# A change to a kernel

A Trainium2 kernel in Tile for eight cores. Each change is traced through the code before it is run; then its result is given, and at the end why.

## The inputs

From the reference program:

~~~python
D_MODEL = 1024
BATCH = 1
SEQ = 512
DEPTH = 2
HG_HEADS = 4
HG_DIM = 64
HG_WIDTH = HG_HEADS * HG_DIM
HG_CHUNK = 64
ATT_HEADS = 4
ATT_DIM = 64
ATT_WIDTH = ATT_HEADS * ATT_DIM
IDX_HEADS = 8
IDX_DIM = 64
TOPK_MAX = 256
Q_BLOCK = 128
ROPE_THETA = 10000.0
SSM_HEADS = 8
SSM_HEADDIM = 64
SSM_WIDTH = SSM_HEADS * SSM_HEADDIM
SSM_GROUPS = 2
SSM_STATE = 128
SSM_CONV = 4
SSM_CHUNK = 128
CONV_CH = SSM_WIDTH + 2 * SSM_GROUPS * SSM_STATE
MIX_WIDTH = HG_WIDTH + ATT_WIDTH + SSM_WIDTH
IN_SPLITS = (HG_WIDTH, HG_WIDTH, HG_WIDTH, HG_WIDTH,
             ATT_WIDTH, ATT_DIM, ATT_DIM, IDX_HEADS * IDX_DIM, IDX_DIM, IDX_HEADS,
             SSM_WIDTH, CONV_CH, SSM_HEADS)
IN_WIDTH = (4 * HG_WIDTH + ATT_WIDTH + 2 * ATT_DIM + IDX_HEADS * IDX_DIM + IDX_DIM + IDX_HEADS
            + SSM_WIDTH + CONV_CH + SSM_HEADS)
D_FF = 2816
EPS = 1e-6
NEG_BIG = -1e30
kernel_name = "hybrid_hgrn2_dsa_ssd_macaron_adaln"
~~~

The reference program's inputs, by name, type and shape, before any split over the cores:

~~~text
x: bfloat16 [1, 512, 1024]
c: bfloat16 [1, 1024]
w_ada: bfloat16 [2, 1024, 9216]
b_ada: bfloat16 [2, 9216]
norm_g: bfloat16 [2, 3, 1024]
w_ffn_gu: bfloat16 [2, 2, 1024, 5632]
w_ffn_down: bfloat16 [2, 2, 2816, 1024]
w_in: bfloat16 [2, 1024, 3536]
w_out: bfloat16 [2, 1024, 1024]
lb_logits: bfloat16 [2, 256]
hg_norm_g: bfloat16 [2, 256]
idx_k_norm_g: bfloat16 [2, 64]
idx_k_norm_b: bfloat16 [2, 64]
conv_w: bfloat16 [2, 4, 1024]
conv_b: bfloat16 [2, 1024]
dt_bias: bfloat16 [2, 8]
a_log: bfloat16 [2, 8]
d_skip: bfloat16 [2, 8]
ssm_norm_g: bfloat16 [2, 512]
final_norm_g: bfloat16 [1024]
~~~

## The kernel

This version passes the check below. Parts that the changes do not touch are left out, as marked.

~~~python
import numpy as np
import ml_dtypes
import concourse.bass as bass
from concourse import mybir
BF = mybir.dt.bfloat16
F32 = mybir.dt.float32
U16 = mybir.dt.uint16
AF = mybir.ActivationFunctionType
OP = mybir.AluOpType
AX = mybir.AxisListType
ET = mybir.EngineType
D = 1024
NT = 512
R = 8
TO = 64
DFF = 2816
FL = 352
MT = ((0, 128), (128, 128), (256, 96))
EPS = 1e-6
NEG = -1e30
NIT = 8
STOP = 9
LEVELS = (64, 32, 16, 8, 4, 2, 1)
GRP = [list(range(8))]
def input_shard_spec():
    m = ("core_a", "core_b", "hbm")
    return {
        "x": (None, m, None),
        "c": (None, m),
        "w_ada": (None, m, None),
        "w_ffn_down": (None, None, m, None),
    }
def _consts():
# ... lines 34 to 36 left out
    def add(name, a):
        nonlocal off
        full = np.zeros((128, a.shape[1]), np.float32)
        full[: a.shape[0]] = a
        cols[name] = (off, a.shape[1])
        parts.append(full)
        off += a.shape[1]
    i128 = np.eye(128, dtype=np.float32)
# ... lines 45 to 70 left out
    add("i2", np.tile(np.eye(64, dtype=np.float32), (2, 2)))
# ... lines 72 to 82 left out
    for L in LEVELS:
        same = (s // (2 * L)) == (t // (2 * L))
        sr = (s // L) % 2 == 1
        tr = (t // L) % 2 == 1
        add_cl.append(same & ((tr & sr & (s <= t)) | (~tr & ~sr & (s > t))))
    add_cl.append(s <= t)
    cl = np.stack(add_cl, 1).astype(np.float32).astype(ml_dtypes.bfloat16)
    masks = np.zeros((128, 5, 128), np.uint16)
    for n, L in enumerate(LEVELS):
        same = (s // (2 * L)) == (t // (2 * L))
        masks[:, max(0, n - 2), :] |= (same & ((s // L) % 2 == 0) & ((t // L) % 2 == 1)).astype(np.uint16)
    inv = 1.0 / (10000.0 ** (np.arange(0, 64, 2, dtype=np.float32) / 64))
    ang = inv[:, None].astype(np.float32) * np.arange(NT, dtype=np.float32)[None, :]
    rope = np.stack([np.tile(np.cos(ang), (4, 1)), np.tile(np.sin(ang), (4, 1))], 1).astype(np.float32)
    tt = np.arange(NT)[:, None]
    ss = np.arange(NT)[None, :]
    cneg = np.where(ss <= tt, 0.0, NEG).astype(np.float32).astype(ml_dtypes.bfloat16)
    return cols, blob, masks, rope, cneg, cl
def kernel(tc, ins, outs):
    nc = tc.nc
    V, S, P, T, Q = nc.vector, nc.scalar, nc.gpsimd, nc.tensor, nc.sync
    cols, blob, masks_np, rope_np, cneg_np, cl_np = _consts()
    d_blob = nc.inline_tensor(blob, name="c_blob")
    d_masks = nc.inline_tensor(masks_np, name="c_masks")
    d_rope = nc.inline_tensor(rope_np, name="c_rope")
    d_cl = nc.inline_tensor(cl_np, name="c_cl")
    d_cneg = nc.inline_tensor(cneg_np, name="c_cneg")
    pid = nc.sync.partition_id()
    hd = pid // 2
    gr = pid // 4
    from contextlib import ExitStack
    es = ExitStack()
    with es, nc.allow_non_contiguous_dma("small loads"), nc.allow_low_precision("bf16 activations"):
        K = es.enter_context(tc.sbuf_pool(name="keep", bufs=1))
        W = es.enter_context(tc.sbuf_pool(name="wts", bufs=1))
        B2 = es.enter_context(tc.sbuf_pool(name="work2", bufs=2))
        B1 = es.enter_context(tc.sbuf_pool(name="work1", bufs=1))
        PS = es.enter_context(tc.psum_pool(name="ps", bufs=4))
        PSS = es.enter_context(tc.psum_pool(name="pss", bufs=1))
        PSN = es.enter_context(tc.psum_pool(name="psn", bufs=1))
        PS2 = es.enter_context(tc.psum_pool(name="ps2", bufs=1))
        def psum(shape=None, dt=F32):
            t = PS.tile([128, 512], F32, name="pst", tag="pst")
            return t
        gate = {"on": None}
        def ldma(out, in_):
            i = nc.sync.dma_start(out=out, in_=in_)
            if gate["on"] is not None:
                tc.add_manual_dep(
                    i.ins,
                    gate["on"].ins.name,
                    mybir.DependencyInfo(mybir.DependencyClass.Sync, mybir.DependencyReason.DATA),
                    reason="keeps the queue free for the exchanges",
                )
            return i
        xr = B1.tile([64, D], BF, name="xr", tag="t3")
        ldma(out=xr[:], in_=ins["x"][0, :, :])
        nfirst = 256
        cb = K.tile([128, cols["gt"][0] + 128], BF, name="cblob")
        ldma(out=cb[:, 0:nfirst], in_=d_blob[:, 0:nfirst])
        crow = K.tile([128, 1], BF, name="crow")
        ldma(out=crow[:], in_=ins["c"][0, :].unsqueeze(1))
        def load_ada(l, j):
            wa = B2.tile([128, 3072], BF, name="wada")
            ldma(out=wa[:], in_=ins["w_ada"][l, :, j * 3072 : (j + 1) * 3072])
            return wa
        wa0 = [load_ada(0, 0)]
        def C(name):
            if name == "triu":
                return C("tones")[:, 0:128]
            if name == "ones":
                return C("tones")[:, 128:256]
            o, n = cols[name]
            return cb[:, o : o + n]
        ident = C("ident")
        def load_gu(l, i):
            gu = B2.tile([128, 8, 2 * FL], BF, name="gu")
            src = ins["w_ffn_gu"][l, i].rearrange("(kt p) n -> p kt n", p=128)
            ldma(out=gu[:, :, 0:FL], in_=src[:, :, bass.ds(pid * FL, FL)])
            ldma(out=gu[:, :, FL : 2 * FL], in_=src[:, :, bass.ds(pid * FL + DFF, FL)])
            return gu
        def load_dn(l, i):
            dn = B2.tile([128, 3, D], BF, name="dn")
            sd = ins["w_ffn_down"][l, i]
            ldma(out=dn[:, 0:2, :], in_=sd[0:256, :].rearrange("(m p) n -> p m n", p=128))
            ldma(out=dn[0:96, 2, :], in_=sd[256:352, :])
            return dn
        def load_ffn(l, i):
            gu = load_gu(l, i)
            return gu, load_dn(l, i)
        def load_mix(l):
            w = ins["w_in"][l].rearrange("(kt p) n -> p kt n", p=128)
            wF = W.tile([128, 8, 640], BF, name="wF")
            wT = W.tile([128, 8, 98], BF, name="wT")
            wO = W.tile([128, 8, 1032], BF, name="wO")
            def ld(dst, o, n):
                ldma(out=dst, in_=w[:, :, bass.ds(o, n)])
            ld(wO[:, :, 0:256], 1024, 256)
            ld(wO[:, :, 256:768], 1408, 512)
            ld(wO[:, :, 768:776], 1984, 8)
            ld(wF[:, :, 128:192], 1280, 64)
            ld(wF[:, :, 192:256], 1920, 64)
            ld(wF[:, :, 0:64], hd * 64 + 256, 64)
            ld(wF[:, :, 64:128], hd * 64, 64)
            ld(wT[:, :, 0:32], pid * 32 + 512, 32)
            ld(wT[:, :, 32:96], 1344, 64)
            ld(wT[:, :, 96:97], pid + 3528, 1)
            mixrest[l] = (ld, wF, wO)
            return wF, wT, wO
        mixrest = {}
        def load_mix2(l):
            ld, wF, wO = mixrest[l]
            ld(wF[:, :, 256:320], pid * 64 + 2504, 64)
            ld(wF[:, :, 320:384], pid * 64 + 1992, 64)
            ld(wF[:, :, 384:512], gr * 128 + 3016, 128)
            ld(wF[:, :, 512:640], gr * 128 + 3272, 128)
            ld(wO[:, :, 776:1032], 768, 256)
        def load_out(l):
            woh = W.tile([96, 8, D], BF, name="woh")
            woa = W.tile([128, 2, D], BF, name="woa")
            wo = ins["w_out"][l]
            ldma(out=woh[64:96, :, :], in_=wo[0:256, :].rearrange("(r p) n -> p r n", p=32))
            ldma(out=woh[0:64, :, :], in_=wo[512:1024, :].rearrange("(r p) n -> p r n", p=64))
            ldma(out=woa[:], in_=wo[256:512, :].rearrange("(a p) n -> p a n", p=128))
            return woh, woa
        ffw = {}
        gu00 = load_gu(0, 0)
        st1 = K.tile([128, 128], BF, name="st1")
        ldma(out=st1[0:48, :], in_=ins["norm_g"].rearrange("l i (t p) -> (l i t) p", p=128))
        ldma(out=st1[48:56, :], in_=ins["final_norm_g"].rearrange("(t p) -> t p", p=128))
        stb = K.tile([72, 2, 128], BF, name="stb")
        ldma(out=stb[:], in_=ins["b_ada"].rearrange("l (t p) -> t l p", p=128))
        onesf = K.tile([128, 1], F32, name="onesf")
        V.memset(onesf[:], 1.0)
        ini = K.tile([128, 2], F32, name="ini")
        bisc = K.tile([128, NIT, 3], F32, name="bisc")
        for hf in range(2):
            rows = slice(64 * hf, 64 * hf + 64)
            for e in range(2):
                kv = 2 * e + hf + 1
                V.memset(ini[rows, e : e + 1], kv / 5.0)
                for it in range(NIT):
                    w0 = 0.2 ** (it + 1)
                    if e == 0:
                        P.memset(bisc[rows, it, 0:1], w0)
                    P.memset(bisc[rows, it, e + 1 : e + 2], kv * (w0 if it == NIT - 1 else w0 - w0 / 5))
        dgs = [K.tile([128, 4, 128], BF, name=f"dg{j}") for j in range(3)]
        dskd = K.tile([64, 64], BF, name="dskd")
        identf = K.tile([64, 64], F32, name="identf")
        V.tensor_copy(identf[:], ident[0:64, 0:64])
        epsc = K.tile([128, 1], F32, name="epsc")
        V.memset(epsc[:], EPS)
        def bc(ap, n):
            return ap.unsqueeze(2).to_broadcast([ap.shape[0], ap.shape[1], n])
        phase = {"set": None, "pre": None, "users": []}
        def dep(frm, to):
            tc.add_manual_dep(
                frm.ins, to.ins.name, mybir.DependencyInfo(mybir.DependencyClass.NoSync, mybir.DependencyReason.DATA), reason="act table"
            )
        def table(name):
            old = phase["users"]
            pre = S.preload_act_table_set(name)
            for u in old:
                dep(pre, u)
            phase.update(set=name, pre=pre, users=[])
        SETS = {
# ... lines 249 to 252 left out
        def act(out, in_, func, **kw):
            need = SETS.get(func)
            if need is not None:
                assert phase["set"] == need, (func, phase["set"])
            i = S.activation(out, in_, func, **kw)
            if need is not None:
                dep(i, phase["pre"])
                phase["users"].append(i)
            return i
        EXPSET = "natural_log_exp_and_others"
        SILUSET = "silu_and_others"
        def rsqrt(ps, parts, n, tag):
            t = B1.tile([128, n], F32, name=tag)
            act(t[parts, :], ps, AF.Ln, bias=epsc[parts, :])
            act(t[parts, :], t[parts, :], AF.Exp, scale=-0.5)
            return t
        xT = K.tile([128, 8, TO], F32, name="xT")
        lastpe = [None]
        def keep_warm(n, src=None):
            p = PS2.tile([128, 1024], F32, name="ps2")
            for k in range(n):
                dep(T.matmul(p[:, 0:512], ident, C("tones") if src is None else src, start=True, stop=True), lastpe[0])
        def rstd_of_x():
            sq = B1.tile([128, 8, TO], BF, name="sq")
            for hf in range(2):
                act(sq[:, 4 * hf : 4 * hf + 4, :], xT[:, 4 * hf : 4 * hf + 4, :], AF.Square)
            ps = psum()
            for d in range(8):
                lastpe[0] = T.matmul(ps[:, 0:TO], C("o1024"), sq[:, d, :], start=d == 0, stop=d == 7)
            return rsqrt(ps[:, 0:TO], slice(0, 128), TO, "rsx")
        def allgather(mine, name, shape, dt):
            every = B1.tile([128, 8] + shape, dt, name=name)
            pat = "R p " + " ".join("abc"[: len(shape)])
            pat = pat + " -> S p R " + " ".join("abc"[: len(shape)])
            with tc.collective(replica_groups=GRP, shared_outs=[every[:]], sems=1) as cc:
                (rv,) = cc.sems
                n = cc.remote_dma_broadcast_einops(every[:], mine, remote_sem=rv, repeat=pat)
                cc.wait_inc(rv, n, acquire=[every[:]])
            return every
        class Pair:
            def __init__(self, shape, dt, names, repeat=None, rearrange=None, tiles=None):
                self.dst = tiles or [B1.tile(shape, dt, name=nm) for nm in names]
                self.kw = dict(repeat=repeat) if repeat else dict(rearrange=rearrange)
            def __enter__(self):
                self.blk = tc.collective(replica_groups=GRP, shared_outs=[t[:] for t in self.dst], sems=2)
                self.cc = self.blk.__enter__()
                self.sems = list(self.cc.sems)
                self.n = []
                return self
            def send(self, k, src):
                self.n.append(self.cc.remote_dma_broadcast_einops(self.dst[k][:], src, remote_sem=self.sems[k], **self.kw))
            def wait(self, k):
                self.cc.wait_inc(self.sems[k], self.n[k], acquire=[self.dst[k][:]])
            def __exit__(self, *a):
                if a[0] is None:
                    self.wait(0)
                    self.wait(1)
                return self.blk.__exit__(*a)
        AGP = "R p a b -> S p R a b"
        def alltoall(src, name, parts, f, dt):
            dst = B1.tile([parts, 8, f], dt, name=name)
            with tc.collective(replica_groups=GRP, shared_outs=[dst[:]], sems=1) as cc:
                (rv,) = cc.sems
                n = cc.remote_dma_broadcast_einops(dst[:], src[:], remote_sem=rv, rearrange="R p S f -> S p R f")
                cc.wait_inc(rv, n, acquire=[dst[:]])
            return dst
        class Behind:
            def __init__(self, eng, cur, key):
                self.eng, self.cur, self.key = eng, cur, key
            def __getattr__(self, name):
                f = getattr(self.eng, name)
                def g(*a, **k):
                    r_ = f(*a, **k)
                    if self.key in self.cur:
                        dep(r_, self.cur[self.key])
                    return r_
                return g
        table(EXPSET)
        sc_ = K.tile([128, 1], BF, name="silc")
        ce = K.tile([128, 2], F32, name="ce")
        act(ce[:, 0:1], crow[:], AF.Exp, scale=-1.0)
        V.tensor_scalar_add(ce[:, 1:2], ce[:, 0:1], 1.0)
        V.reciprocal(ce[:, 0:1], ce[:, 1:2])
        V.tensor_mul(sc_[:], ce[:, 0:1], crow[:])
        mod = K.tile([128, 2, 72], F32, name="mod")
        def ada_mm(wa, dst, after=None):
            n = 24 * len(wa)
            ps = psum()
            for j in range(n):
                m_ = T.matmul(ps[:, j : j + 1], wa[j // 24][:, (j % 24) * 128 : (j % 24 + 1) * 128], sc_[:], start=True, stop=True)
                if after is not None:
                    dep(m_, after)
            return V.tensor_copy(dst, ps[:, 0:n])
        def ada_mv(l, wa, tag):
            n = 24 * len(wa)
            pm = B1.tile([128, n], F32, name="pm" + tag)
            ada_mm(wa, pm[:])
            return allgather(pm[:], "evm" + tag, [n], F32)
        def ada_fin(l, ev, j0, n):
            red = V.tensor_reduce(mod[:, l, j0 : j0 + n], ev[:].rearrange("p r j -> p j r"), AX.X, OP.add)
            V.tensor_add(mod[:, l, j0 : j0 + n], mod[:, l, j0 : j0 + n], bada[:, l, j0 : j0 + n])
            return red
        evm0 = ada_mv(0, wa0[0:1], "a")
        ps = PS.tile([128, 1024], BF, name="pstb", tag="pst")
        for d in range(8):
            T.transpose(ps[:, d * TO : d * TO + TO], xr[:, d * 128 : (d + 1) * 128], ident[0:64, 0:64])
        V.tensor_copy(xT[:].rearrange("p d t -> p (d t)"), ps[:, 0:512])
        r0 = rstd_of_x()
        keep_warm(9, wa0[0][:, 0:512])
        hx = B2.tile([128, 8, TO], BF, name="hown")
        with Pair([128, 8, 4, TO], BF, ("every0", "every1"), repeat=AGP) as pr_:
            for hf in range(2):
                ds_ = slice(4 * hf, 4 * hf + 4)
                V.tensor_mul(hx[:, ds_, :], xT[:, ds_, :], r0[:].unsqueeze(1).to_broadcast([128, 4, TO]))
                pr_.send(hf, hx[:, ds_, :])
        ev0 = pr_.dst
        ps = PS.tile([128, 1024], BF, name="pstb", tag="pst")
        T.transpose(ps[:, 0:56], st1[0:56, :], ident[0:56, 0:56])
        ng = K.tile([128, 56], F32, name="ng")
        V.tensor_copy(ng[:], ps[:, 0:56])
        bada = K.tile([128, 2, 72], F32, name="bada")
        for l in range(2):
            ps = PS.tile([128, 1024], BF, name="pstb", tag="pst")
            T.transpose(ps[:, 0:72], stb[:, l, :], ident[0:72, 0:72])
            V.tensor_copy(bada[:, l, :], ps[:, 0:72])
        Am = K.tile([128, 2, 3, 8], F32, name="Am")
        Gm = K.tile([128, 2, 3, 8], F32, name="Gm")
        def modprep(l, i):
            scl = mod[:, l, 24 * i + 8 : 24 * i + 16]
            V.scalar_tensor_tensor(Am[:, l, i, :], scl, 1.0, ng[:, (l * 3 + i) * 8 : (l * 3 + i) * 8 + 8], OP.add, OP.mult)
            V.tensor_scalar_mul(Gm[:, l, i, :], mod[:, l, 24 * i + 16 : 24 * i + 24], 1.0 if i == 1 else 0.5)
        gate["on"] = ada_fin(0, evm0, 0, 24)
        modprep(0, 0)
        st2 = K.tile([32, 2, 128], BF, name="st2")
        V.memset(st2[:], 0.0)
        hs = K.tile([1, 2, 3], BF, name="hs")
        lbrow = K.tile([1, 2, 64], BF, name="lbrow")
        smalls = [
            (lbrow[:], ins["lb_logits"][:, bass.ds(hd * 64, 64)].unsqueeze(0)),
            (st2[0:8, :, 0:64], ins["ssm_norm_g"].rearrange("l (r p) -> r l p", p=64)),
            (st2[0:8, :, 64:96], ins["hg_norm_g"].rearrange("l (r p) -> r l p", p=32)),
            (st2[25:26, :, 64:128], ins["idx_k_norm_g"][:, :].unsqueeze(0)),
            (st2[26:27, :, 64:128], ins["idx_k_norm_b"][:, :].unsqueeze(0)),
        ]
        for j, (o, n) in enumerate(((pid * 64, 64), (gr * 128 + 512, 128), (gr * 128 + 768, 128))):
            smalls.append((st2[8 + 5 * j : 12 + 5 * j, :, 0:n], ins["conv_w"].rearrange("l k c -> k l c")[:, :, bass.ds(o, n)]))
            smalls.append((st2[12 + 5 * j : 13 + 5 * j, :, 0:n], ins["conv_b"][:, :].unsqueeze(0)[:, :, bass.ds(o, n)]))
        for j, nm in enumerate(("dt_bias", "a_log", "d_skip")):
            smalls.append((hs[:, :, j : j + 1], ins[nm][:, bass.ds(pid, 1)].unsqueeze(0)))
        def some(n):
            for _ in range(min(n, len(smalls))):
                o_, i_ = smalls.pop(0)
                ldma(out=o_, in_=i_)
        ffw[0, 0] = (gu00, load_dn(0, 0))
        some(3)
        wa0.append(load_ada(0, 1))
        some(4)
        wa0.append(load_ada(0, 2))
        some(3)
        ldma(out=cb[:, nfirst:], in_=d_blob[:, nfirst:])
        some(2)
        ropo = K.tile([128, 2, TO], F32, name="ropo")
# ... lines 415 to 417 left out
        rope = K.tile([128, 2, NT], F32, name="rope")
        ldma(out=rope[:], in_=d_rope[:, :, :])
        some(9)
        mk = K.tile([128, 5, 128], U16, name="mk")
        clt = K.tile([128, 8, 128], BF, name="clt")
        cneg = K.tile([64, NT], BF, name="cneg")
        def load_consts():
            ldma(out=cneg[:], in_=d_cneg[bass.ds(pid * TO, TO), :])
            ldma(out=clt[:], in_=d_cl[:, :, :])
            ldma(out=mk[:], in_=d_masks[:, :, :])
        prm = K.tile([128, 2, 32], F32, name="prm")
        hsb = K.tile([128, 2, 3], F32, name="hsb")
        lbr = K.tile([128, 2, 256], F32, name="lbr")
        lbt = K.tile([128, 64], F32, name="lbt")
        def params(si):
            for l in range(2):
                ps = PS.tile([128, 1024], BF, name="pstb", tag="pst")
# ... lines 435 to 452 left out
        def norm_h(l, i):
            xa = B1.tile([128, 8, TO], F32, name="xa", tag="t1")
            xb = B1.tile([128, 8, TO], F32, name="xb", tag="t2")
            h = B2.tile([128, 8, TO], BF, name="hown")
# ... lines 457 to 459 left out
            r = rstd_of_x()
            keep_warm(4 if i == 1 else 10)
            with Pair([128, 8, 4, TO], BF, ("every0", "every1"), repeat=AGP) as pr_:
                for hf, q_ in enumerate(hs_):
# ... lines 464 to 470 left out
        def ffn(l, i, ev, mid=None, wait=None):
            gu, dn = ffw[l, i]
            table(SILUSET)
            actv = B1.tile([128, 3, NT], BF, name="act", tag="actv")
            p2 = PS2.tile([128, 1024], F32, name="ps2")
# ... lines 476 to 486 left out
            for m, (mo, mw) in enumerate(MT):
                sg = B2.tile([128, NT], BF, name="sg")
                si = act(sg[0:mw, :], pp[m][0][0:mw, :], AF.Silu)
                V.tensor_mul(actv[0:mw, m, :], sg[0:mw, :], pp[m][1][0:mw, :])
            table(EXPSET)
            if mid is not None:
                mid(si)
            snd = B1.tile([128, 2, 8, 4, TO], BF, name="snd", tag="big")
            with Pair([128, 8, 256], BF, ("rc0", "rc1"), rearrange="R p S f -> S p R f") as pr_:
                for d in range(8):
# ... lines 497 to 501 left out
                    if d % 2 == 0:
                        V.tensor_scalar_mul(snd[:, d // 4, :, d % 4, :], src, gs)
                    else:
                        act(snd[:, d // 4, :, d % 4, :], src, AF.Identity, scale=gs)
                    if d % 4 == 3:
                        hf = d // 4
                        pr_.send(hf, snd[:, hf].rearrange("p s d j -> p s (d j)"))
            rcs = pr_.dst
            if wait is not None:
                wait()
            pt = psum()
            for hf in range(2):
                for r in range(8):
                    lastpe[0] = T.matmul(pt[:, 256 * hf : 256 * hf + 256], ident, rcs[hf][:, r, :], start=r == 0, stop=r == 7)
                if hf == 0:
                    keep_warm(3)
                q_ = slice(4 * hf, 4 * hf + 4)
                V.tensor_add(xT[:, q_, :], xT[:, q_, :], pt[:, 256 * hf : 256 * hf + 256].rearrange("p (d j) -> p d j", d=4))
        def prep(l):
            pr = prm[:, l, :]
            for j, np_ in enumerate((64, 128, 128)):
                for k in range(4):
                    P.tensor_scalar_mul(dgs[j][0:np_, k, 0:np_], ident[0:np_, 0:np_], pr[0:np_, 8 + 5 * j + k : 9 + 5 * j + k])
            P.tensor_scalar_mul(dskd[:], ident[0:64, 0:64], hsb[0:64, l, 2:3])
        def mixer(l, h, ev, early_loads, late_loads, fill):
# ... lines 527 to 543 left out
            wm = B1.tile([128, 8], F32, name="wm")
            dep(V.tensor_reduce(wm[:], wF[:, :, 192:256], AX.X, OP.add), hlast[0])
            V.tensor_scalar_mul(wm[:], wm[:], 1.0 / 64)
            wFc = B1.tile([128, 8, 128], BF, name="wFc")
            P.tensor_copy(wFc[:, :, 0:64], wF[:, :, 128:192])
            V.tensor_sub(wFc[:, :, 64:128], wF[:, :, 192:256], bc(wm[:], 64))
            qr = B1.tile([128, 6, TO], BF, name="qr")
# ... lines 551 to 553 left out
            qf = B1.tile([128, 6, TO], BF, name="qf")
            qt1 = B1.tile([128, 6, TO], F32, name="qt1", tag="t1")
            qt2 = B1.tile([128, 6, TO], F32, name="qt2", tag="t2")
# ... lines 557 to 561 left out
            wq = B1.tile([128, 4], F32, name="wq")
            V.tensor_copy(wq[:], pw[:, 0:4])
            dw = B1.tile([128, 4, 128], BF, name="dw")
            for a in range(4):
                P.tensor_scalar_mul(dw[:, a, :], C("i2"), wq[:, a : a + 1])
            gm = B1.tile([96, 8, TO], BF, name="gm")
            P.tensor_copy(gm[0:64, :, :], bc(pr[0:64, 0:8], TO))
            def projF(o, lo=0, hi=8, p=None, w=wF):
                if p is None:
                    p = psum()
                for kt in range(lo, hi):
                    T.matmul(
                        p[:].rearrange("p (r j) -> p r j", r=8), w[:, kt, o : o + 128], ev[kt // 4][:, :, kt % 4, :], start=kt == 0, stop=kt == 7
                    )
                return p
            xpad = B1.tile([64, NT + 4], BF, name="xpad")
            bpad = B1.tile([128, NT + 4], BF, name="bpad")
            cpad = B1.tile([128, NT + 4], BF, name="cpad")
            for t in (xpad, bpad, cpad):
                P.memset(t[:, 0:3], 0.0)
            zr = B1.tile([64, NT], BF, name="zr")
            with tc.high_priority(offset=400):
                pk = projF(0, w=wFc)
                isq = B1.tile([128, NT], BF, name="isq", tag="isq")
                act(isq[64:128, :], pk[64:128, :], AF.Square)
                kr = B1.tile([128, NT], BF, name="kr")
# ... lines 588 to 595 left out
            with tc.high_priority(offset=400):
# ... lines 597 to 599 left out
                iy = B1.tile([128, NT], F32, name="iy", tag="t3")
# ... lines 601 to 603 left out
            ff = B1.tile([64, NT], F32, name="ff")
            qh = B1.tile([128, 256], BF, name="qh")
# ... lines 606 to 611 left out
            with tc.high_priority(offset=400):
                prk = psum()
                T.matmul(prk[:], C("rot"), kr[:], start=True, stop=True)
                kt1 = B1.tile([128, NT], F32, name="kt1", tag="t1")
                kt2 = B1.tile([128, NT], F32, name="kt2", tag="t2")
                kf = B1.tile([128, NT], BF, name="kf")
# ... lines 618 to 620 left out
            with tc.high_priority(offset=400):
                pkw = psum()
                T.matmul(pkw[:], C("swp"), kf[:], start=True, stop=True)
                kf2 = B1.tile([128, NT], BF, name="kf2")
                S.copy(kf2[:], pkw[:])
            big = B1.tile([128, 4096], BF, name="mixbig", tag="big")
            rl = big[:, 0:2048].rearrange("p (a t) -> p a t", a=4)
            pscr = PSS.tile([128, 512], F32, name="pscr", tag="pscr")
            with tc.high_priority(offset=400):
                for r in (1, 0):
                    rows = slice(64 * r, 64 * r + 64)
                    src = kf if r == 1 else kf2
                    for m in range(2):
                        a = 2 * r + m
# ... lines 635 to 637 left out
                        if m == 0:
                            lastr = act(rl[:, a, :], p[:], AF.Relu)
                        else:
                            V.tensor_relu(rl[:, a, :], p[:])
                for n, a in enumerate((2, 3, 0, 1)):
                    T.matmul(pscr[:], dw[:, a, :], rl[:, a, :], start=n == 0, stop=n == 3, skip_group_check=True)
                lohi = B1.tile([128, 2], F32, name="lohi")
# ... lines 645 to 647 left out
                ssb = B1.tile([128, NT], F32, name="ssb", tag="t3")
                S.copy(ssb[:], pscr[:])
                rng = B1.tile([128, 1], F32, name="rng")
                V.tensor_sub(rng[:], lohi[:, 1:2], lohi[:, 0:1])
                stp = B1.tile([128, NIT, 3], F32, name="stp")
                V.tensor_scalar_mul(stp[:], bisc[:], rng[:])
                t0 = B1.tile([128, 2], F32, name="t00")
                V.tensor_scalar(t0[:], ini[:], rng[:], lohi[:, 0:1], OP.mult, OP.add)
            thr = B1.tile([128, 1], F32, name="thr")
            msend = B1.tile([96, 8, TO], BF, name="msend")
            pna = PSN.tile([128, 512], F32, name="pna", tag="pn")
            pnb = PSS.tile([128, 512], F32, name="pnb", tag="pscr")
            t0b = B1.tile([128, 2], F32, name="t0b")
            P.tensor_sub(t0b[:], t0[:], stp[:, 0, 1:3])
            cur = {}
            def crit():
                ta, tb = t0[:, 0:1], t0[:, 1:2]
                bs = t0b
                for it in range(NIT):
                    jk = B2.tile([128, NT], BF, name="jk")
                    jk2 = B1.tile([128, NT], BF, name="jk2")
                    cna = B2.tile([128, 1], F32, name="cna")
                    cnb = B2.tile([128, 1], F32, name="cnb")
                    cur["s"] = act(jk[:], ssb[:], AF.Sign, bias=ta, scale=-1.0, accum_out=cna[:])
                    cur["v"] = V.tensor_scalar(jk2[:], ssb[:], tb, None, OP.is_ge, OP.add, accum_out=cnb[:])
                    ia = B2.tile([128, 1], BF, name="ia")
                    P.tensor_scalar(ia[:], cna[:], 256.5, None, OP.is_le)
                    ib = B2.tile([128, 1], BF, name="ib")
                    P.tensor_scalar(ib[:], cnb[:], 127.5, None, OP.is_ge)
                    for p_ in (pna, pnb):
                        T.matmul(p_[:, it : it + 1], C("i2"), ia[:], start=True, stop=False)
                        cur["t"] = T.matmul(p_[:, it : it + 1], C("i2"), ib[:], start=False, stop=True)
                    if it == NIT - 1:
                        V.scalar_tensor_tensor(thr[:], pnb[:, it : it + 1], stp[:, it, 0:1], bs[:, 0:1], OP.mult, OP.add)
                    else:
                        t2a = B2.tile([128, 1], F32, name="t2a")
                        t2b = B2.tile([128, 1], F32, name="t2b")
# ... lines 685 to 687 left out
                        bs = B2.tile([128, 2], F32, name="bs")
# ... lines 689 to 691 left out
                ngm = B1.tile([128, NT], BF, name="ngm")
                pa = [
                    PSS.tile([128, 512], F32, name="pa0", tag="pscr"),
                    PSN.tile([128, 512], F32, name="pa1", tag="pn"),
                ]
                for r in range(2):
                    src = kf if r == 0 else kf2
                    for b in range(2):
                        T.matmul(
# ... lines 701 to 708 left out
                mx = B1.tile([128, 2], F32, name="mx")
                rs = B1.tile([128, 2], F32, name="rs")
                ri = B1.tile([128, 2], F32, name="ri")
                pe = big[:, 2048:3072].rearrange("p (a t) -> p a t", a=2)
                dri = B1.tile([128, 2, 128], BF, name="dri")
# ... lines 714 to 720 left out
                for a in range(2):
# ... lines 722 to 726 left out
                    if a == 0:
                        S.copy(pT[:, a, :, :].rearrange("p j t -> p (j t)"), pt[:])
                    else:
                        V.tensor_copy(pT[:, a, :, :].rearrange("p j t -> p (j t)"), pt[:])
                    yield
# ... lines 732 to 744 left out
            mixa = B1.tile([128, 2, TO], BF, name="mixa")
            hv = B1.tile([128, 4, 32], BF, name="hv")
            av = B1.tile([128, 4, 64], BF, name="av")
            dtr = B1.tile([128, 4], F32, name="dtr")
            sz = B1.tile([64, NT], BF, name="sz")
            fx = []
            def actx(*a, **k):
                r_ = act(*a, **k)
                if "s" in cur:
                    dep(r_, cur["s"])
                return r_
            VX, SX, TX = Behind(V, cur, "v"), Behind(S, cur, "s"), Behind(T, cur, "t")
# ... lines 757 to 772 left out
            def early():
# ... lines 774 to 779 left out
                sgt = B1.tile([96, 8, TO], BF, name="sgt")
# ... lines 781 to 788 left out
                for j, (t, np_) in enumerate(((xpad, 64), (bpad, 128), (cpad, 128))):
                    p = psum()
                    for k in range(4):
                        TX.matmul(p[0:np_, :], dgs[j][0:np_, k, 0:np_], t[:, k : k + NT], start=k == 0, stop=k == 3)
                    pcv.append(p)
                    if j == 1:
                        yield
# ... lines 796 to 799 left out
                for j, np_ in enumerate((64, 128, 128)):
                    f = B1.tile([np_, NT], BF, name=f"fx{j}")
                    actx(f[:], pcv[j][0:np_, :], AF.Silu, bias=pr[0:np_, 12 + 5 * j : 13 + 5 * j])
                    fx.append(f)
                table(EXPSET)
                P.tensor_mul(gm[64:96, :, :], sgt[64:96, :, :], bc(pr[64:96, 0:8], TO))
                yield
            dts = B1.tile([128, 4], F32, name="dts")
            ms = B1.tile([128, 1280], BF, name="ms")
            mo = (0, 512, 896, 1152, 1280)
            def ssm_a():
                t1 = B1.tile([128, 4], F32, name="t1s")
                t2 = B1.tile([128, 4], F32, name="t2s")
# ... lines 813 to 816 left out
                dta = B1.tile([128, 4], F32, name="dta")
                VX.tensor_scalar_mul(dta[:], dts[:], hsb[:, l, 1:2])
                dh = B1.tile([128, 2, 4], BF, name="dh")
# ... lines 820 to 847 left out
                ncs = B1.tile([128, 4], F32, name="ncs")
                VX.tensor_scalar_mul(ncs[:], pcc[:, 0:4], -1.0)
                dgm = B1.tile([128, 4, 128], F32, name="dgm", tag="t1")
# ... lines 851 to 860 left out
            def ssm_b():
                xs, bm, cm = fx
                pxt = PS.tile([128, 1024], BF, name="pstb", tag="pst")
                for j in range(4):
                    TX.transpose(pxt[:, j * 64 : j * 64 + 64], xs[:, j * 128 : j * 128 + 128], ident[0:64, 0:64])
                xdt = B1.tile([128, 4, 64], BF, name="xdt")
                VX.tensor_mul(xdt[:], pxt[:, 0:256].rearrange("p (j d) -> p j d", j=4), bc(dts[:], 64))
                for j in range(4):
                    p = psum()
                    TX.matmul(p[:, 128 * j : NT], bm[:, 128 * j : 128 * j + 128], cm[:, 128 * j : NT], start=True, stop=True)
                    mj = ms[:, mo[j] : mo[j + 1]]
                    VX.tensor_mul(mj, p[:, 128 * j : NT], mj)
                    if j != 2:
                        yield
                py = psum()
                TX.matmul(py[0:64, :], dskd[:], xs[:], start=True, stop=False, skip_group_check=True)
                for j in range(4):
                    TX.matmul(py[0:64, 128 * j : NT], xdt[:, j, :], ms[:, mo[j] : mo[j + 1]], start=False, stop=j == 3, skip_group_check=True)
                VX.tensor_mul(msend[0:64, :, :].rearrange("p s j -> p (s j)"), py[0:64, :], sz[:])
                yield
            def hgrn():
# ... lines 882 to 885 left out
                u = B1.tile([128, 256], F32, name="hu")
# ... lines 887 to 889 left out
                ls = B1.tile([128, 256], F32, name="hls")
                VX.scalar_tensor_tensor(ls[:], fl, 0.0, u[:], OP.min, OP.subtract)
                kl = B1.tile([128, 256], F32, name="hkl")
                VX.tensor_sub(kl[:], ls[:], fl)
                yield
                kT = B1.tile([128, 4, 64], BF, name="hkT")
                kT2 = kT[:].rearrange("p b k -> p (b k)")
                lh = B1.tile([128, 2, 256], BF, name="hlh")
                if l == 0:
# ... lines 899 to 901 left out
                    VX.scalar_tensor_tensor(lh[:, 1, :], ls[:], fmin, lh[:, 0, :], OP.max, OP.subtract)
                else:
                    lf = u
                    actx(kl[:], kl[:], AF.Exp)
# ... lines 906 to 915 left out
                pkt = PS.tile([128, 1024], BF, name="pstb", tag="pst")
# ... lines 917 to 920 left out
                kh = B1.tile([128, 256], BF, name="hkh")
                VX.tensor_copy(kh[:], pkt[:, 0:256])
                yield
                ee = B1.tile([128, 2, 8, 128], BF, name="hee", tag="rc0")
                qq = B1.tile([128, 2, 8, 128], BF, name="hqq", tag="rc1")
                kk = B1.tile([128, 2, 7, 128], BF, name="hkk", tag="actv")
                for c in range(2):
                    pD = PS2.tile([128, 1024], F32, name="ps2")
# ... lines 929 to 944 left out
                s4 = B1.tile([128, 4, 128], BF, name="s4")
# ... lines 946 to 961 left out
                ebe = B1.tile([128, 256], BF, name="ebe")
                actx(ebe[:], pbe[:, 0:256], AF.Exp)
                eto = B1.tile([128, 2], F32, name="eto")
                actx(eto[:], pbe[:, 257:259], AF.Exp)
                ke = B1.tile([128, 4, 64], BF, name="ke")
# ... lines 967 to 973 left out
                sst = B1.tile([128, 3, 32], F32, name="sst")
                VX.tensor_copy(sst[:].rearrange("p a b -> p (a b)"), pst3[:, 0:96])
                Hb = B1.tile([128, 3, 32], BF, name="Hb")
                H2 = B1.tile([128, 32], F32, name="H2")
# ... lines 978 to 981 left out
                pdg = B1.tile([128, 256], BF, name="pdg")
# ... lines 983 to 985 left out
                hvd = B1.tile([128, 4, 32], BF, name="hvd")
# ... lines 987 to 992 left out
                for n2 in range(3):
                    p = PS2.tile([128, 1024], F32, name="ps2")
                    nm = 2 if n2 < 2 else 1
                    for a in range(2):
                        rows = slice(64 * a, 64 * a + 64)
                        for m in range(nm):
                            n = 2 * n2 + m
                            for c in range(2):
                                o0 = a * 512 + m * 256 + c * 128
                                if n == 0:
                                    TX.matmul(p[:, o0 : o0 + 128], kk[rows, c, 2, :], qq[rows, c, 2, :], start=True, stop=True)
                                    for lv, (M, offs) in enumerate(((64, (0,)), (32, (0, 64)))):
                                        for o in offs:
                                            TX.matmul(
                                                p[o : o + M, o0 + o + M : o0 + o + 2 * M],
                                                kk[rows, c, lv, o : o + M],
                                                qq[rows, c, lv, o + M : o + 2 * M],
                                                start=True,
                                                stop=True,
                                                tile_position=(64 * a, o),
                                            )
                                else:
                                    TX.matmul(p[:, o0 : o0 + 128], kk[rows, c, n + 2, :], qq[rows, c, n + 2, :], start=True, stop=True)
                    pv4 = p[:].rearrange("p (a m x) -> p a m x", a=2, m=2)
                    for m in range(nm):
                        n = 2 * n2 + m
                        VX.copy_predicated(
                            s4v,
                            mk[:, n, :].unsqueeze(1).unsqueeze(1).to_broadcast([128, 2, 2, 128]),
                            pv4[:, :, m, :].rearrange("p a (c t) -> p a c t", c=2),
                        )
                    yield
                po = [psum(), psum()]
                for i in range(4):
                    a, c = i // 2, i % 2
                    mm = [(hv[:, i, :], s4[:, i, :]), (hvd[:, i, :], ident)]
                    if i > 0:
                        mm.append((Hb[64 * a : 64 * a + 64, i - 1, :], qq[64 * a : 64 * a + 64, c, 7, :]))
                    for n, (x_, y_) in enumerate(mm):
                        TX.matmul(po[a][64:96, c * 128 : c * 128 + 128], x_, y_, start=n == 0, stop=n == len(mm) - 1)
                for a in range(2):
                    SX.copy(msend[64:96, 4 * a : 4 * a + 4, :].rearrange("p s j -> p (s j)"), po[a][64:96, 0:256])
                yield
            ck, hg, eg = crit(), hgrn(), early()
            live = {"c": ck, "h": hg, "e": eg}
            def step(w):
                g_ = live.get(w)
                if g_ is None:
                    return False
                with tc.high_priority(offset={"c": 600, "h": 300}.get(w, 0)):
                    try:
                        next(g_)
                        return True
                    except StopIteration:
                        live[w] = None
                        return False
            live["a"] = ssm_a()
            step("h")
            step("h")
            vals()
            for w in "hhecahhcaehcahhcahhc":
                step(w)
            while step("a"):
                pass
            for w in "echehc":
                step(w)
            while step("e"):
                step("c")
            live["e"] = ssm_b()
            while any(live.values()):
                for w in "cehe":
                    step(w)
            mrc = alltoall(msend[:], "mrc", 96, TO, BF)
            if fill is not None:
                fill(cur["t"])
            late_loads()
            msq = B1.tile([96, 8, TO], BF, name="msq", tag="isq")
            act(msq[:], mrc[:], AF.Square)
            mg = B1.tile([96, 8, TO], BF, name="mg")
            V.tensor_mul(mg[:], mrc[:], gm[:])
            pst_ = psum()
            sl = C("sel")
            for hh in range(4):
                g0 = 4 * (hh // 2)
                for k in range(4):
                    T.matmul(pst_[0:64, hh * 64 : hh * 64 + 64], sl[0:96, 0:64], msq[:, g0 + k, :], start=k == 0, stop=k == 3)
            for hh in range(4):
                for k in range(2):
                    lastpe[0] = T.matmul(pst_[64:96, hh * 64 : hh * 64 + 64], sl[0:96, 64:96], msq[:, 2 * hh + k, :], start=k == 0, stop=k == 1)
            keep_warm(5)
            mr = rsqrt(pst_[0:96, 0:256], slice(0, 96), 256, "mrt")[0:96, :].rearrange("p (h t) -> p h t", h=4)
            m2 = B1.tile([96, 4, 2, TO], BF, name="m2")
            V.tensor_mul(
                m2[:], mg[:].rearrange("p (h a) t -> p h a t", a=2), mr.unsqueeze(2).to_broadcast([96, 4, 2, TO])
            )
            pos = [
                PSN.tile([128, 512], F32, name="pout0", tag="pn"),
                PSS.tile([128, 512], F32, name="pout1", tag="pscr"),
            ]
            rt = B1.tile([128, 8, TO], F32, name="rtmp", tag="t3")
            for hf in range(2):
                pout = pos[hf]
                for k in range(4):
                    d = 4 * hf + k
                    for a in range(2):
                        T.matmul(
                            pout[:, k * 64 : k * 64 + 64], woa[:, a, d * 128 : d * 128 + 128], mixa[:, a, :], start=a == 0, stop=False
                        )
                    for r in range(8):
                        T.matmul(
                            pout[:, k * 64 : k * 64 + 64],
                            woh[:, r, d * 128 : d * 128 + 128],
                            m2[:, r // 2, r % 2, :],
                            start=False,
                            stop=r == 7,
                        )
                q_ = slice(4 * hf, 4 * hf + 4)
                V.tensor_mul(rt[:, q_, :], pout[:, 0:256].rearrange("p (d j) -> p d j", d=4), bc(Gm[:, l, 1, q_], TO))
                V.tensor_add(xT[:, q_, :], xT[:, q_, :], rt[:, q_, :])
        for l in range(2 if STOP > 3 else 1):
            if l == 0:
                ev = ev0
                for d in range(8):
                    evd = ev[d // 4][:, :, d % 4, :]
                    if d % 3 == 2:
                        act(evd, evd, AF.Identity, scale=Am[:, 0, 0, d : d + 1], bias=mod[:, 0, d : d + 1])
                    else:
                        V.tensor_scalar(evd, evd, Am[:, 0, 0, d : d + 1], mod[:, 0, d : d + 1], OP.mult, OP.add)
            else:
                _, ev = norm_h(l, 0)
            evs = {}
            def wait0():
                evs["b"] = ada_mv(0, wa0[1:3], "")
            def mid0(si):
                params(si)
                prep(0)
            ffn(l, 0, ev, mid0 if l == 0 else None, wait0 if l == 0 else None)
            if l == 0:
                ada_fin(0, evs["b"], 24, 48)
                modprep(0, 1)
                modprep(0, 2)
            else:
                prep(1)
            if STOP == 1:
                break
            h, ev = norm_h(l, 1)
            wa1 = []
            def early_loads():
                ffw[l, 1] = load_ffn(l, 1)
                if l == 0:
                    wa1.append(load_ada(1, 0))
                    wa1.append(load_ada(1, 1))
            def late_loads():
                if l == 0:
                    wa1.append(load_ada(1, 2))
                    mixw[1] = load_mix(1)
                    load_mix2(1)
                    ffw[1, 0] = load_ffn(1, 0)
            pm1 = B1.tile([128, 72], F32, name="pm1") if l == 0 else None
            def fill(after):
                ada_mm(wa1[0:2], pm1[:, 0:48], after)
            def wait1():
                ada_mm(wa1[2:3], pm1[:, 48:72])
                evs["c"] = allgather(pm1[:], "evm1", [72], F32)
            mixer(l, h, ev, early_loads, late_loads, fill if l == 0 else None)
            if STOP == 2:
                break
            _, ev = norm_h(l, 2)
            ffn(l, 1, ev, None, wait1 if l == 0 else None)
            if l == 0:
                ada_fin(1, evs["c"], 0, 72)
                for i in range(3):
                    modprep(1, i)
        xf = B1.tile([128, 8, TO], F32, name="xa", tag="t1")
        xo = B2.tile([128, 8, TO], BF, name="hown")
        for hf in range(2):
            q_ = slice(4 * hf, 4 * hf + 4)
            V.tensor_mul(xf[:, q_, :], xT[:, q_, :], bc(ng[:, 48 + 4 * hf : 52 + 4 * hf], TO))
        r = rstd_of_x()
        ov = outs[0][0].rearrange("(r t) (a f) -> a t r f", t=TO, a=2)
        evf = [B1.tile([64, 8, 512], BF, name="evf0", tag="big"), B2.tile([64, 8, 512], BF, name="evf1", tag="gu")]
        with Pair(None, None, None, repeat="R p a -> S p R a", tiles=evf) as pr_:
            for hf in range(2):
                q_ = slice(4 * hf, 4 * hf + 4)
                V.tensor_mul(xo[:, q_, :], xf[:, q_, :], r[:].unsqueeze(1).to_broadcast([128, 4, TO]))
                pf_ = PS.tile([128, 1024], BF, name="pstb", tag="pst")
                for d in range(4):
                    T.transpose(pf_[0:64, d * 128 : d * 128 + 128], xo[:, 4 * hf + d, :], ident)
                fin = B1.tile([64, 512], BF, name=f"fin{hf}", tag=f"rc{hf}")
                if hf == 0:
                    S.copy(fin[:], pf_[0:64, 0:512])
                else:
                    V.tensor_copy(fin[:], pf_[0:64, 0:512])
                pr_.send(hf, fin[:])
        for hf in range(2):
            (Q if hf == 0 else S).dma_start(out=ov[hf], in_=evf[hf][:])
~~~

## The check

Each version is built for the chip and then run in the instruction-level simulator with its race detector on. The run must end, and the outputs must be finite and agree with the reference within bounds. A version can fail by a data race, a semaphore race, a deadlock, NaN or inf, wrong values, a read of memory that it has not written, or a refusal by the build. The simulator fills memory that was never written with NaN and refuses most reads of bytes that still belong to an earlier tile. Tile gives a tile its slot at its first write; tiles of one tag take their slots in the order in which the code first writes them, while other ready work may be reordered; a deadlock over slots is found when the kernel is built.

## Change 1, to the kernel above

~~~diff
--- before.py
+++ after.py
@@ -143,7 +143,7 @@
         crow = K.tile([128, 1], BF, name="crow")
         ldma(out=crow[:], in_=ins["c"][0, :].unsqueeze(1))
         def load_ada(l, j):
-            wa = B2.tile([128, 3072], BF, name="wada")
+            wa = B1.tile([128, 3072], BF, name="wadb") if (l, j) == (1, 2) else B2.tile([128, 3072], BF, name="wada")
             ldma(out=wa[:], in_=ins["w_ada"][l, :, j * 3072 : (j + 1) * 3072])
             return wa
         wa0 = [load_ada(0, 0)]
@@ -1058,6 +1058,7 @@
                 step(w)
             while step("e"):
                 step("c")
+            late_loads()
             live["e"] = ssm_b()
             while any(live.values()):
                 for w in "cehe":
@@ -1065,7 +1066,6 @@
             mrc = alltoall(msend[:], "mrc", 96, TO, BF)
             if fill is not None:
                 fill(cur["t"])
-            late_loads()
             msq = B1.tile([96, 8, TO], BF, name="msq", tag="isq")
             act(msq[:], mrc[:], AF.Square)
             mg = B1.tile([96, 8, TO], BF, name="mg")
@@ -1142,17 +1142,16 @@
                 if l == 0:
                     wa1.append(load_ada(1, 0))
                     wa1.append(load_ada(1, 1))
+                    wa1.append(load_ada(1, 2))
             def late_loads():
                 if l == 0:
-                    wa1.append(load_ada(1, 2))
                     mixw[1] = load_mix(1)
                     load_mix2(1)
                     ffw[1, 0] = load_ffn(1, 0)
             pm1 = B1.tile([128, 72], F32, name="pm1") if l == 0 else None
             def fill(after):
-                ada_mm(wa1[0:2], pm1[:, 0:48], after)
+                ada_mm(wa1, pm1[:], after)
             def wait1():
-                ada_mm(wa1[2:3], pm1[:, 48:72])
                 evs["c"] = allgather(pm1[:], "evm1", [72], F32)
             mixer(l, h, ev, early_loads, late_loads, fill if l == 0 else None)
             if STOP == 2:
~~~

### Trace

1. Hunks, in order.
 - `load_ada`: (1,2) now goes to `B1` tag `wadb`, [128, 3072] bf16, 6144 B per partition. Other calls keep `B2` tag `wada`, two slots.
 - `late_loads()` moves from after `alltoall` and `fill` to before `ssm_b()` is created.
 - `load_ada(1, 2)` moves into `early_loads`. `late_loads` keeps `load_mix(1)`, `load_mix2(1)`, `load_ffn(1, 0)`.
 - `fill` runs `ada_mm(wa1, pm1[:], after)`, 72 columns. `wait1` keeps only the allgather.

2. `wada` slots: (0,0) takes slot 0, (0,1) slot 1, (0,2) slot 0, (1,0) slot 1, (1,1) slot 0. The old readers are `evm0`, `keep_warm(9, wa0[0][:, 0:512])` and `wait0`, all in or before ffn(0,0). (1,2) has its own slot. No cycle there.

3. Does `fill` index correctly? n = 24·3 = 72. j=0 reads `wa[0]` columns 0:128, j=36 reads `wa[1]` 1536:1664, j=71 reads `wa[2]` 2944:3072. Output columns 0..71 are 288 B in one 2 KiB bank, each a closed start/stop matmul. The copy to `pm1[:]` is [128,72] from [128,72]. PSUM source, VectorE, SBUF output is legal.

4. Who writes `wa1[2]` before that read? `early_loads`, whose call is in left-out lines. The old `fill` already needed `wa1[0:2]` from the same function, and the third append sits in the same `if l == 0`. `wait1` runs in ffn(0,1), after the mixer, so `pm1` is wholly written by `fill`. At l=1 `fill` and `wait1` are not passed.

5. Does the earlier `load_mix(1)` overwrite live weights? `wF`, `wT`, `wO` have one slot each. Printed readers (`wm`, `wFc`, `projF`) precede it. `vals()` is finished, and `early` and `ssm_a` are drained by `while step("e")` and `while step("a")`. `ssm_b` uses `fx`, `dskd`, `ms`, `xdt`, none of them weights. Parts of `hgrn` and `crit` are left out. The new tile's first write waits for the old tile's release by all accessors, so no overwrite follows.

6. Can those waits block the Sync queue in a cycle? The old readers are PE, Vector and Pool work that needs no later load and not the `mrc` exchange. `load_ffn(1, 0)` takes slots of (0,0), released after ffn(0,0). No cycle is seen. `dep(m_, after)` has both ends on PE, and 24 more matmuls follow `cur["t"]`; nothing earlier waits on them.

7. Space for `wadb`. All pools stay open together through `es`. The Trainium skill's SBUF page gives 224 KiB active and about 208 KiB (212992 B) usable after the DMA scratch. Printed bytes per partition:
 - `K`: `rope` 4096, `dg` 3072, `xT`, `clt`, `lbr` 2048 each, `mk` 1280, `cneg` 1024 and the small ones: about 20480 without `cblob`. `cblob`: ident, o1024, i2, rot, swp and gt at 128, `sel` 96, and `tones` 512 because `keep_warm` streams it into `p[:, 0:512]`; at least 1376 columns, 2752 B. At least about 23232.
 - `W`: 10240 + 1568 + 16512 + 16384 + 4096 = 48800.
 - `B2`: `wada` 12288, `gu` 22528, `dn` 12288, `hown`, `sg`, `jk` 2048 each, small 56: about 53280.
 - `B1`: t1–t3 6144, `sq`+`rsx` 1280, `every` 8192, `actv` 3584, `big` 8192, rc0/rc1 8192, `pm`/`evm` tiles 5184: 40768. Mixer preparation from `wm` to `kf2` about 16460. `msend`, `jk2`, `ngm`, `dri`, `mixa`, `hv`, `av`, `sz`, `sgt`, `fx`, `ms` about 12290. `hgrn` tiles and `xdt` about 9150. `mrc`, `mg`, `mrt`, `m2` 4096. Small about 400. About 83160.

8. Sum before: 23232 + 48800 + 53280 + 83160 = 208472 B, under 212992 by about 4.4 KiB, and left-out tiles only add. After: 208472 + 6144 = 214616 B, about 1.6 KiB over. Is a byte recovered elsewhere? No: `wada` still keeps both slots, since (0,1), (0,2), (1,0) and (1,1) use them, and no other tile is removed. `wadb` shares no tag.

9. Correction to the precision: the page says "≈208 KiB", so the exact limit is not certain, but the excess is on printed tiles alone.

10. Data flow, slots and ordering close. The fault met first is allocation, during the build: `wadb` adds 6 KiB to a kernel with at most about 4.4 KiB left. The forecast is a refusal for lack of SBUF space; the remaining doubt is the exact limit.

Verdict before the run: the build refuses it (chance of passing: 24 in 100).

### Result

The version was refused by the build.

~~~text
ValueError: Not enough space for pool "work1" with 89.5 kb per partition, max_allocated=0 in MemoryType.SB. There was 84.09375 kb per partition left
Pool allocated at kernel.py:131
~~~

## Trying a fix

Steps 7, 8 and 10 found it: `wadb` adds 6 KiB to pool `work1`, `B1` here. The message's 89.5 kb needed against 84.09375 kb left is 5.40625 kb over; without `wadb` it is 83.5 kb. Tag `dn` in `B2` already has 6144 B slots.

~~~diff
--- before.py
+++ after.py
@@ -144,5 +144,5 @@
         ldma(out=crow[:], in_=ins["c"][0, :].unsqueeze(1))
         def load_ada(l, j):
-            wa = B1.tile([128, 3072], BF, name="wadb") if (l, j) == (1, 2) else B2.tile([128, 3072], BF, name="wada")
+            wa = B2.tile([128, 3072], BF, name="wadb", tag="dn") if (l, j) == (1, 2) else B2.tile([128, 3072], BF, name="wada")
             ldma(out=wa[:], in_=ins["w_ada"][l, :, j * 3072 : (j + 1) * 3072])
             return wa
~~~

`work1` falls to 83.5 kb under 84.09375 kb, and `work2` keeps its size because `dn` and `wadb` are both 6144 B. First writes in `dn` run (0,0), (0,1), `wadb`, (1,0), (1,1). The new risk is that `dn` (1,0) waits for `fill` or for ffn(0,1); neither reads it, so no cycle is seen. The earlier `late_loads()` against left-out lines keeps some doubt. Chance of passing: 84 in 100.

The patched version passed the check.

The pass bears out that the shared `dn` slots hold `wadb` without a deadlock, and it was not run on a chip. The patch cures the fault for the check. It gives up the slot of `wadb`'s own: `load_ada(1, 2)` now needs a `dn` slot, and `dn` (1,0) must wait for `fill` or ffn(0,1) to free one. Which of the two frees it is not shown. Tag `gu`, also in `B2`, has slots large enough too, but no run tried it.

## Why change 1 failed

The deciding rule comes from the message: a pool's whole per-partition size must fit in what is left for it. `wadb` has a tag to itself in a `bufs=1` pool, so its bytes are added in full, and the two `wada` slots stay because the other loads use them. Before the change (1, 2) was held in `wada`, and no such tile existed.

On a chip. The build refuses this version, so no program exists and nothing reaches a chip.

The trace in hindsight. The trace's forecast was right. Steps 7 and 8 decided it: a 6144 B tile in a nearly full SBUF.

Step 7's "small 56" is false: seven small `B2` tags, two slots each, padded to 32 B come to 448 B, which makes the printed `B2` tiles 53696 B, not "about 53280". Its `B1` total, "About 83160", falls short: the message gives 89.5 kb with `wadb`, so 83.5 kb or 85504 B without it. Step 8's "about 1.6 KiB over" should be 5.40625 kb, and the room before the change was 608 B, within step 10's bound of "at most about 4.4 KiB".

The `cblob` width in step 7 is inferred, since the lines that set it are left out. Step 9's "the excess is on printed tiles alone" is therefore unsupported: the 1624 B it found is less than the 2752 B inferred for `cblob`. The result shows that the excess is real, but it does not print the whole limit that step 9 doubts.

The patched version keeps the earlier `late_loads()` and the 72 columns in `fill`, and its pass agrees with steps 3 to 5. Step 2's slot for `wadb` alone was never run, and step 6's claim that `load_ffn(1, 0)` takes the slots of (0,0) no longer describes `dn`.

To carry over. When a change gives a load a tag of its own, add the tile's bytes per partition times the number of the tag's slots (here the pool's `bufs`) to the pools' total and check whether any old tag shrinks in return. Count each small tile padded to 32 B, since hundreds of bytes can matter.
